# A change to a kernel

A Trainium2 kernel in Tile. Each change is traced through the code before it is run; then its result is given, and at the end why.

## The inputs

From the reference program:

~~~python
D_MODEL = 2048
BATCH = 1
SEQ = 256
DEPTH = 1
N_META = 16
EPS = 1e-6
GDN_QK_HEADS = 16
GDN_V_HEADS = 32
GDN_HEAD_DIM = 128
GDN_CONV = 4
GDN_CHUNK = 64
ATT_HEADS = 16
ATT_KV_HEADS = 2
ATT_HEAD_DIM = 128
IDX_HEADS = 16
IDX_HEAD_DIM = 128
TOPK_MAX = 256
Q_BLOCK = 128
NEG = -1e30
ROPE_THETA = 500000.0
ROPE_FRACTION = 4
D_FF = 3 * D_MODEL
FFN_CONV = 3
GDN_QK_W = GDN_QK_HEADS * GDN_HEAD_DIM
GDN_V_W = GDN_V_HEADS * GDN_HEAD_DIM
GDN_CONV_W = 2 * GDN_QK_W + GDN_V_W
ATT_Q_W = ATT_HEADS * ATT_HEAD_DIM
ATT_KV_W = ATT_KV_HEADS * ATT_HEAD_DIM
IDX_Q_W = IDX_HEADS * IDX_HEAD_DIM
IN_SPLITS = (GDN_QK_W, GDN_QK_W, GDN_V_W,
             GDN_V_W, GDN_V_HEADS, GDN_V_HEADS,
             ATT_Q_W, ATT_KV_W, ATT_KV_W,
             IDX_Q_W, IDX_HEAD_DIM, IDX_HEADS,
             D_MODEL, D_MODEL)
D_IN = sum(IN_SPLITS)
kernel_name = 'hybrid_gdn_dsa_gated_block'
_drawn_inputs = setup_inputs
def setup_inputs(seed: int = 0) -> dict:
    key = jax.random.key(seed)
    ks = jax.random.split(key, 18)
    f32 = jnp.float32
    def nrm(k, shape, scale):
        return jax.random.normal(k, shape, f32) * scale
    def gain(k, shape):
        return 1.0 + 0.05 * jax.random.normal(k, shape, f32)
    last_tap = (jnp.arange(FFN_CONV) == FFN_CONV - 1).astype(f32)[:, None]
    return {
        'x': nrm(ks[0], (BATCH, SEQ, D_MODEL), 1.0),
        'meta_tokens': nrm(ks[1], (N_META, D_MODEL), 1.0),
        'mix_pre_g': gain(ks[2], (DEPTH, D_MODEL)),
        'w_in': nrm(ks[3], (DEPTH, D_MODEL, D_IN), D_MODEL ** -0.5),
        'gdn_conv_w': nrm(ks[4], (DEPTH, GDN_CONV, GDN_CONV_W), GDN_CONV ** -0.5),
        'gdn_a_log': jnp.log(jax.random.uniform(ks[5], (DEPTH, GDN_V_HEADS), f32, 1.0, 16.0)),
        'gdn_dt_bias': nrm(ks[6], (DEPTH, GDN_V_HEADS), 0.1),
        'gdn_norm_g': gain(ks[7], (DEPTH, GDN_HEAD_DIM)),
        'w_branch_gdn': nrm(ks[8], (DEPTH, GDN_V_W, D_MODEL), GDN_V_W ** -0.5),
        'w_branch_att': nrm(ks[9], (DEPTH, ATT_Q_W, D_MODEL), ATT_Q_W ** -0.5),
        'w_out': nrm(ks[10], (DEPTH, D_MODEL, D_MODEL), D_MODEL ** -0.5),
        'mix_post_g': gain(ks[11], (DEPTH, D_MODEL)),
        'ffn_pre_g': gain(ks[12], (DEPTH, D_MODEL)),
        'w_up': nrm(ks[13], (DEPTH, D_MODEL, 2 * D_FF), D_MODEL ** -0.5),
        'ffn_conv_w': nrm(ks[14], (DEPTH, FFN_CONV, 2 * D_FF), 0.3) + last_tap,
        'ffn_conv_b': nrm(ks[15], (DEPTH, 2 * D_FF), 0.02),
        'w_down': nrm(ks[16], (DEPTH, D_FF, D_MODEL), D_FF ** -0.5),
        'ffn_post_g': gain(ks[17], (DEPTH, D_MODEL)),
    }
def setup_inputs(seed=0):
    import zlib
    import numpy as np
    out = dict(_drawn_inputs(seed))
    spreads = {}
    factors = {'gdn_dt_bias': 3.502, 'ffn_conv_b': 3.934}
    for name, (base, spread) in spreads.items():
        noise = np.random.default_rng([zlib.crc32(name.encode()), seed]).standard_normal(out[name].shape)
        drawn = base * np.exp(spread * noise) if base else spread * noise
        out[name] = __import__('jax').numpy.asarray(drawn.astype(out[name].dtype))
    for name, factor in factors.items():
        out[name] = (out[name] * factor).astype(out[name].dtype)
    return out
~~~

## The kernel

This version passes the check below. Parts that the changes do not touch are left out, as marked.

~~~python
import math
from contextlib import ExitStack
import numpy as np
import concourse.bass as bass
from concourse import mybir
F = mybir.dt.float32
FR = mybir.dt.float32r
AF = mybir.ActivationFunctionType
OP = mybir.AluOpType
AX = mybir.AxisListType
P = 128
L = 272
Q0 = 14
NQ = L - Q0
D = 2048
KT = D // P
# ... lines 17 to 21 left out
LNEXP = "natural_log_exp_and_others"
_C = dict(gq=0, gk=2048, gv=4096, gz=8192, gb=12288, ga=12320, aq=12352, ak=14400, av=14656,
          iq=14912, ik=16960, iw=17088, gate_gdn=17104, gate_att=19152)
def _w_in_units():
    a = [("misc", 0), ("ik", 0), ("ak", 0), ("ak", 1), ("av", 0), ("av", 1)]
# ... lines 27 to 35 stand in the diff
    for t in range(3):
        for i in range(16):
            a += [("ug", 16 * t + i), ("uv", 16 * t + i)]
            if t and i == 1:
                a += [("down", (t - 1, c)) for c in range(16)]
    return a + [("down", (2, c)) for c in range(16)]
# ... lines 42 to 74 left out
class Stream:
    RAW, HI, LO = 3, 5, 4
    def __init__(self, tc, ctx, w):
# ... lines 78 to 84 left out
        self.raw = ctx.enter_context(tc.tile_pool(name="wraw", bufs=self.RAW))
        self.hi_p = ctx.enter_context(tc.tile_pool(name="whi", bufs=self.HI))
        self.lo_p = ctx.enter_context(tc.tile_pool(name="wlo", bufs=self.LO))
        self.t, self.h, self.p = {}, {}, {}
        self.loaded = self.rounded = self.made = 0
    def load(self, upto):
        while self.loaded < min(upto, len(UNITS)):
            u = self.loaded
# ... lines 93 to 98 stand in the diff
    def round(self, upto):
        while self.rounded < min(upto, self.n):
            s = self.rounded
            self.h[s] = self.hi_p.tile([P, 8, P], FR, name="whi", tag="whi")
            self.nc.scalar.activation(self.h[s], self.part(s), AF.Copy)
            self.rounded += 1
    def rest(self, upto):
        while self.made < min(upto, self.n):
            s = self.made
            hi = self.h.pop(s)
            lo = self.lo_p.tile([P, 8, P], FR, name="wlo", tag="wlo")
            self.nc.vector.tensor_tensor(out=lo, in0=self.part(s), in1=hi.bitcast(F), op=OP.subtract)
            self.p[s] = (hi, lo)
            u, h = self.order[s]
            self.made += 1
            if h:
                del self.t[u]
                self.load(self.loaded + 1)
    def at(self, s):
        self.round(s + self.HI)
        self.rest(s + self.LO)
EV, PE = 0, 1
class Background:
    def __init__(self, most):
        self.q, self.most = [], most
    def add(self, g, phase=EV, post=False):
        self.q.append([g, phase, post])
    def tick(self, phase):
        n = 0
        for e in list(self.q):
            n += not e[2]
            if e[1] == phase and (e[2] or n <= self.most):
                try:
                    e[1] = next(e[0])
                except StopIteration:
                    self.q.remove(e)
    def flush(self):
        while any(e[2] for e in self.q):
            for e in [e for e in self.q if e[2]]:
                try:
                    e[1] = next(e[0])
                except StopIteration:
                    self.q.remove(e)
    def drain(self):
# ... lines 143 to 151 stand in the diff
        const = pool(ctx, "const", 1)
        dram = pool(ctx, "dram", 1, space=bass.MemoryType.DRAM)
        psg = pool(ctx, "psg", 3, space=bass.MemoryType.PSUM)
        psb = pool(ctx, "psb", 5, space=bass.MemoryType.PSUM)
        S = Stream(tc, ctx, w)
        rows = pool(ctx, "rows", 57)
        def R(name, dt=F):
            return rows.tile([P, L], dt, name=name, tag="r")
        def BP(name="bp"):
            return psb.tile([P, 512], F, name=name, tag="bp")
        def MM(o, l, r, start=True, stop=True):
            nc.tensor.matmul(o, lhsT=l, rhs=r, start=start, stop=stop)
        def TT(o, a, b, op, eng=None):
            (eng or nc.vector).tensor_tensor(out=o, in0=a, in1=b, op=op)
        def STT(o, a, s, b, op0, op1):
            nc.vector.scalar_tensor_tensor(out=o, in0=a, scalar=s, in1=b, op0=op0, op1=op1)
        def TS(o, a, s1, s2, op0, op1=None, eng=None):
            e = eng or nc.vector
            if op1 is None:
                e.tensor_scalar(out=o, in0=a, scalar1=s1, scalar2=None, op0=op0)
            else:
# ... lines 173 to 182 stand in the diff
                TT(lo, src, hi.bitcast(F), OP.subtract)
            else:
                ACT(hi, src, scale=g)
                STT(lo, src, g, hi.bitcast(F), OP.mult, OP.subtract)
        kc = const.tile([P, _nk], F, name="kc")
        pm = const.tile([P, _nm], F, name="pm")
        K = lambda n: kc[:, _K[n]]
        M = lambda n: pm[:, _M[n]]
        ident = K("ident")
        g0 = const.tile([P, KT], F, name="g0")
        one = const.tile([P, P], F, name="one")
        nc.vector.memset(one, 1.0)
# ... lines 195 to 239 stand in the diff
        free = {}
        def until(*what):
            while not done.issuperset(what):
                yield EV
        def take(**n):
            while any(free.get(k, 0) >= v for k, v in n.items()):
                yield EV
            for k in n:
                free[k] = free.get(k, 0) + 1
        def give(*ks):
# ... lines 250 to 256 stand in the diff
                bg.tick(EV)
                S.at(s)
                wh, wl = S.p.pop(s)
                for k in range(8):
                    a, b = hi[8 * h + k][:, t0:t0 + n], lo[8 * h + k][:, t0:t0 + n]
                    MM(p[:m, :n], wh[:, k, :m], a, start=first and h + k == 0, stop=False)
                    MM(p[:m, :n], wh[:, k, :m], b, start=False, stop=False)
# ... lines 264 to 269 stand in the diff
        def gemm2(posts, hi, lo, t0, n, ms=(P, P)):
            ps = [psg.tile([P, 512], F, name="acc", tag="acc") for _ in range(2)]
            for h in range(2):
# ... lines 273 to 275 left out
                for k in range(8):
                    a, b = hi[8 * h + k][:, t0:t0 + n], lo[8 * h + k][:, t0:t0 + n]
                    for (wh, wl), p, m in zip(ws, ps, ms):
                        MM(p[:m, :n], wh[:, k, :m], a, start=h + k == 0, stop=False)
                        MM(p[:m, :n], wl[:, k, :m], a, start=False, stop=False)
                    for (wh, wl), p, m in zip(ws, ps, ms):
                        MM(p[:m, :n], wh[:, k, :m], b, start=False, stop=h == 1 and k == 7)
# ... lines 283 to 290 stand in the diff
        )
        g_dram = dram.tile([32, L], F, name="g_dram")
        b_dram = dram.tile([32, L], F, name="b_dram")
# ... lines 294 to 298 left out
        att = ExitStack()
        aw = pool(att, "attw", 1)
# ... lines 301 to 309 left out
        def post_misc(p):
            s32, s64 = slice(0, 32), slice(32, 64)
            a, e = R("sa"), R("se")
# ... lines 313 to 318 stand in the diff
            ACT(e[s64], e[s64], AF.Exp, scale=-1.0)
            ACT(e[s64], e[s64], AF.Ln, bias=1.0)
# ... lines 321 to 337 left out
        def gen_misc():
            p = BP()
            parts = ((0, 128), (128, 128), (256, 16))
# ... lines 341 to 362 left out
            ACT(ng[:, 1, :], r[:, :32])
            done.add("misc")
# ... lines 365 to 375 stand in the diff
        vt = aw.tile([P, 2, 2, P], F, name="vt")
        vt3 = aw.tile([16, 2, P], F, name="vt3")
        qsp = aw.tile([P, 16, 2], F, name="qsp")
        kr, aqr = {}, {}
        score = aw.tile([P, 424], F, name="score")
# ... lines 381 to 383 left out
        madd = aw.tile([P, 416], F, name="madd")
        def post_k(name):
            def f(p):
                kr[name] = R("kr" + name)
                yield from rope(kr[name], p, 0, L)
                done.add(name)
            return f
# ... lines 391 to 397 stand in the diff
                        nc.tensor.transpose(t[:n, 128 * i:128 * i + 128], r[:, a0:a0 + n], ident)
                    yield EV
# ... lines 400 to 406 left out
        def post_iq(h):
            def f(p):
# ... lines 409 to 428 left out
                bg.add(gen())
            return f
        def gen_topk():
# ... lines 432 to 438 stand in the diff
            for _ in range((TOPK + 4) // 8):
                for i, sl in enumerate((slice(0, 148), slice(148, 424))):
                    nc.vector.max(out=m8[:, i], in_=score[:, sl])
# ... lines 442 to 444 left out
            for sl, a0, n, q0 in ((SA, 0, 144, 16), (SB, 144, 272, 144)):
                TS(madd[:, a0:a0 + n], score[:, sl], TAKEN, NEG, OP.not_equal, OP.mult)
# ... lines 447 to 453 stand in the diff
            def f(p):
                r = aqr[h] = R("aqr")
                yield from rope(r, p, Q0, NQ)
                nc.gpsimd.tensor_copy(out=qsp[:, h, :], in_=r[:, 0:2])
                if h == 15:
                    bg.add(gen_first())
                    for hh in range(16):
                        bg.add(gen_att(hh))
# ... lines 462 to 489 left out
        def gen_att(h):
# ... lines 491 to 536 left out
            MM(o[:, 130:258], vt3[:, g, :], pt3[:, 128:256], start=False)
            yield EV
            ro = R("ao")
# ... lines 540 to 546 stand in the diff
        k3_dram = dram.tile([8, 16, 16], F, name="k3_dram")
        t_dram = [dram.tile([16, 2, 4, 32, 32], F, name=f"t_dram{b}") for b in range(2)]
# ... lines 549 to 552 left out
        kq = {}
        raw = {}
# ... lines 555 to 565 stand in the diff
                yield from conv4(raw["k", h], p, 16 + h, L, 0)
            return f
        def post_gq(h):
            def f(p):
                raw["q", h] = R("qraw")
                yield from conv4(raw["q", h], p, h, NQ, 4)
                if h % 2:
                    yield EV
                    for hh in (h - 1, h):
                        ACT(raw["k", hh], raw["k", hh], AF.Silu)
                        ACT(raw["q", hh][:, :NQ], raw["q", hh][:, :NQ], AF.Silu)
                    nc.scalar.preload_act_table_set(LNEXP)
                    for hh in (h - 1, h):
                        bg.add(gen_kq(hh))
                    if h % 8 == 7:
                        bg.add(gen_inv(h // 8))
            return f
        def gen_kq(h):
            k, q = raw.pop(("k", h)), raw.pop(("q", h))
# ... lines 585 to 594 stand in the diff
            yield EV
            for t, n, _, s in both:
                TT(t[:, :n], t[:, :n], s[:, :n], OP.mult)
            del both, s, t
            while sum(("head", 2 * j + 1) not in done for j in kq) == 8:
                yield EV
            yield PE
            kq[h] = kqp.tile([P, 2, 416], F, name="kq", tag="kq")
# ... lines 603 to 619 left out
            for j in range(4):
                sl = slice(32 * j, 32 * j + 32)
# ... lines 622 to 628 stand in the diff
            pr = inv.tile([P, 32, 32], F, name="pr", tag="pr")
            tm = inv.tile([P, 32, 32], F, name="tm", tag="tm")
# ... lines 631 to 657 left out
            for n, l, kk, g, be, t in both:
                sh = [P if n == 32 else 16, n, n]
# ... lines 660 to 672 left out
            for n, l, kk, g, be, t in both:
                sh = [P if n == 32 else 16, n, n]
# ... lines 675 to 680 left out
            a3 = n3a[b] = const.tile([16, 16, 16], F, name=f"a3_{b}")
            for d in range(2):
                TT(a3[:, d::2, :], e3[:, d::2, :], kq3[:, :, 1, :], OP.mult)
# ... lines 684 to 696 stand in the diff
            nc.gpsimd.tensor_copy(out=p3, in_=t3.rearrange("p a b -> p b a"))
            nc.sync.dma_start(out=t_dram[b].rearrange("h t b j i -> (h t b) (j i)"),
                              in_=tm.rearrange("p a b -> p (a b)"))
# ... lines 700 to 702 left out
            nc.sync.dma_start(out=u3_dram[b].rearrange("h j i -> h (j i)"), in_=p3.rearrange("p a b -> p (a b)"))
            yield EV
# ... lines 705 to 711 stand in the diff
        def open_heads():
            gw.append(pool(heads, "gw", 1))
            for i in range(3):
                z = gw[0].tile([P, 2, P], F, name=f"zb{i}")
                nc.gpsimd.memset(z, 0.0)
                zb.append(z)
        def W(name, shape, bufs):
            return gw[0].tile(shape, F, name=name, tag=name, bufs=bufs)
        def post_gv(h):
            def f(p):
                raw["v", h] = R("vraw")
                yield from conv4(raw["v", h], p, 32 + h, L, 0)
            return f
# ... lines 725 to 731 stand in the diff
                        ACT(raw["v", hh], raw["v", hh], AF.Silu)
                        ACT(raw["z", hh][:, :NQ], raw["z", hh][:, :NQ], AF.Silu)
                    nc.scalar.preload_act_table_set(LNEXP)
                    for hh in (h - 1, h):
                        bg.add(gen_head(hh))
            return f
        def gen_head(h):
# ... lines 739 to 758 left out
            t0 = W("t0", [P, 2, 64], 2)
            for o, s, m, n in ((u, 0, "bd", 4), (t0, 1, "m2", 2)):
                sh = [P, 2, n, 32]
# ... lines 762 to 771 left out
            vb, vb3 = W("vb", [P, 2, P], 4), W("vb3", [16, P], 4)
            for i in range(2):
# ... lines 774 to 779 stand in the diff
            sec = (nn[:, 0:128], nn[:, 272:400])
            yield PE
            p = BP()
# ... lines 783 to 788 left out
            for r0_, s0 in ((32, 0), (96, 32)):
                sl = slice(r0_, r0_ + 32)
# ... lines 791 to 835 left out
            MM(p[:, 242:258], vb3, n3a[b][:, e, :], start=False)
            give("late")
            yield EV
# ... lines 839 to 847 stand in the diff
            yield EV
            TT(o[:, :NQ], o[:, :NQ], s[:, :NQ], OP.mult)
# ... lines 850 to 879 stand in the diff
        def reload(src, r=None):
# ... lines 881 to 895 stand in the diff
                t = [reload(spill["o"][k + e]) for e in range(2)]
                yield EV
                yield EV
                for e in range(2):
# ... lines 900 to 912 stand in the diff
                mg[c] = R("mg")
                TT(mg[c][:, :NQ], p[:, :NQ], gates.pop(("ga", c))[:, :NQ], OP.mult)
                return
                yield
            return f
        def post_bgdn(c):
            def f(p):
                t, m = gates.pop(("gg", c)), mg.pop(c)
                TT(t[:, :NQ], p[:, :NQ], t[:, :NQ], OP.mult)
                TT(m[:, :NQ], m[:, :NQ], t[:, :NQ], OP.add)
                h_, l_ = R("mh", FR), R("ml", FR)
                mh.append(h_)
                ml.append(l_)
                yield EV
# ... lines 927 to 939 stand in the diff
                pools2.append(pool(ctx, "rows2", 69))
                bg.add(gen_osplit())
# ... lines 942 to 948 stand in the diff
        xr = [R2("xr") for _ in range(16)]
        for k in range(16):
# ... lines 951 to 961 stand in the diff
                ACT(s[:, :NQ], p[:, :NQ], AF.Square)
                ACT(m[:, :NQ], p[:, :NQ], scale=M("mix_post")[:, c:c + 1])
                total(ssm[:, :NQ], c, s[:, :NQ], nc.vector if c > 12 else nc.gpsimd)
                mrows.append(m)
                return
                yield
            return f
        bg.flush()
        gemm2([post_wout(0), post_wout(1)], mh, ml, 0, NQ)
        for c in range(2, 16):
            gemm(post_wout(c), mh, ml, 0, NQ)
# ... lines 973 to 994 stand in the diff
            def f(p):
                j = c + (0 if name == "ug" else 48)
                t, y = R("t_up"), R("y_up")
# ... lines 998 to 1006 left out
                else:
                    g = half.pop(c)
                    TT(y[:, :NS], y[:, :NS], g[:, :NS], OP.mult)
                    yield EV
                    h_, l_ = acth[c], actl[c] = R2("acth", FR), R2("actl", FR)
# ... lines 1012 to 1018 stand in the diff
        def post_down(t, c):
            def f(p):
# ... lines 1021 to 1025 left out
                if t == 2:
                    s = R("sq3")
                    ACT(s[:, :NS], acc[c][:, :NS], AF.Square)
                    ACT(acc[c][:, :NS], acc[c][:, :NS], scale=M("ffn_post")[:, c:c + 1])
                    total(ss3[:, :NS], c, s[:, :NS], nc.vector if c > 12 else nc.gpsimd)
# ... lines 1031 to 1039 stand in the diff
                    bg.flush()
                ks = range(16 * t, 16 * t + 16)
                gemm(post_down(t, c), [acth[k] for k in ks], [actl[k] for k in ks], 0, NS)
# ... lines 1043 to 1048 stand in the diff
        rstd(ss3[:, :NS], ss3[:, :NS], D, NS)
        for c in range(16):
# ... lines 1051 to 1055 left out
def _pack(i):
# ... lines 1057 to 1079 left out
    prm = np.zeros((P, _nm), np.float32)
    cols = lambda a: a.reshape(-1, P).T
# ... lines 1082 to 1084 left out
    for n, s in (("gconv", "gdn_conv_w"), ("fconv", "ffn_conv_w")):
        a = f(s)[0]
        prm[:, _M[n]] = a.T.reshape(-1, P, a.shape[0]).transpose(1, 0, 2).reshape(P, -1)
# ... lines 1088 to 1094 stand in the diff
    arrays = _pack(inputs)
    nc = _bacc.Bacc("TRN2", target_bir_lowering=False, num_devices=1)
# ... lines 1097 to 1105 stand in the diff
~~~

## The check

Each version is built for the chip and then run in the instruction-level simulator with its race detector on. The run must end, and the outputs must be finite and agree with the reference within bounds. A version can fail by a data race, a semaphore race, a deadlock, NaN or inf, wrong values, a read of memory that it has not written, or a refusal by the build. The simulator fills memory that was never written with NaN and refuses most reads of bytes that still belong to an earlier tile. Tile gives a tile its slot at its first write; tiles of one tag take their slots in the order in which the code first writes them, while other ready work may be reordered; a deadlock over slots is found when the kernel is built.

## Change 1, to the kernel above

~~~diff
--- before.py
+++ after.py
@@ -27,9 +27,8 @@
     a += [("iq", h) for h in range(16)] + [("aq", h) for h in range(16)]
     kq = lambda lo: [(n, h) for h in range(lo, lo + 8) for n in ("gk", "gq")]
     vz = lambda lo: [(n, h + e) for h in range(lo, lo + 16, 2) for n in ("gv", "gz") for e in (0, 1)]
-    a += kq(0) + [("gate_att", c) for c in range(16)] + vz(0)
-    a += kq(8) + [("gate_gdn", c) for c in range(16)] + vz(16)
-    return a
+    gates = [(n, c) for n in ("gate_att", "gate_gdn") for c in range(16)]
+    return a + kq(0) + gates[:12] + vz(0) + kq(8) + gates[12:24] + vz(16) + gates[24:]
 W_IN = _w_in_units()
 def _ffn_units():
     a = []
@@ -93,6 +92,11 @@
             self.t[u] = self.raw.tile([P, KT, P], F, name="wraw", tag="wraw")
             self.nc.sync.dma_start(out=self.t[u], in_=self.w[u])
             self.loaded += 1
+    def load_half(self, u, h):
+        if not h:
+            self.t[u] = self.raw.tile([P, KT, P], F, name="wraw", tag="wraw")
+            self.loaded += 1
+        self.nc.sync.dma_start(out=self.t[u][:, 8 * h:8 * h + 8, :], in_=self.w[u, :, 8 * h:8 * h + 8, :])
     def part(self, s):
         u, h = self.order[s]
         return self.t[u][:, 8 * h:8 * h + 8, :]
@@ -143,9 +147,8 @@
         while self.q:
             self.tick(EV)
             self.tick(PE)
-def build(tc, x, meta_w, cst, prm, out, dbg=None, stop=None):
+def build(tc, x, w, cst, prm, out):
     nc = tc.nc
-    w = meta_w
     with ExitStack() as ctx:
         ctx.enter_context(tc.manual_schedule())
         pool = lambda c, n, b, **k: c.enter_context(tc.tile_pool(name=n, bufs=b, **k))
@@ -173,10 +176,6 @@
                 e.tensor_scalar(out=o, in0=a, scalar1=s1, scalar2=s2, op0=op0, op1=op1)
         def ACT(o, a, f=AF.Copy, **k):
             nc.scalar.activation(o, a, f, **k)
-        def DUMP(name, ap, shape):
-            if dbg is not None and name in dbg:
-                t = nc.dram_tensor("dbg_" + name, shape, F, kind="ExternalOutput").ap()
-                nc.gpsimd.dma_start(out=t, in_=ap)
         def split_row(hi, lo, src, g=None):
             if g is None:
                 ACT(hi, src)
@@ -195,45 +194,64 @@
         ep0 = const.tile([P, 1], F, name="ep0")
         nc.vector.memset(ep0, 1e-6)
         ones, eps = one, ep0
+        ones_r = const.tile([P, P], FR, name="oner")
+        nc.scalar.preload_act_table_set(LNEXP)
+        ACT(ones_r, one)
         start = ExitStack()
         sp_ = pool(start, "start", 1)
         xa = sp_.tile([P, KT, L], F, name="xa")
         nc.scalar.dma_start(out=g0, in_=prm[:, _M["mix_pre"]])
-        for i in range(8):
-            nc.sync.dma_start(out=xa[:, 2 * i:2 * i + 2, :], in_=x[:, 2 * i:2 * i + 2, :])
+        def load_x(a, b):
+            nc.sync.dma_start(out=xa[:, a:b, :], in_=x[:, a:b, :])
+        load_x(0, 2)
+        S.load_half(0, 0)
+        S.load_half(1, 0)
+        load_x(2, 4)
+        load_x(4, 8)
+        S.load_half(0, 1)
+        S.load_half(1, 1)
+        load_x(8, 12)
+        load_x(12, 16)
         S.load(S.RAW)
-        nc.scalar.dma_start(out=kc, in_=cst)
-        nc.scalar.dma_start(out=pm, in_=prm)
-        nc.scalar.preload_act_table_set(LNEXP)
+        nc.sync.dma_start(out=kc, in_=cst)
+        nc.sync.dma_start(out=pm, in_=prm)
+        def total(acc, c, sq, eng, first=None):
+            if c == 0 if first is None else first:
+                eng.tensor_copy(out=acc, in_=sq)
+            else:
+                TT(acc, acc, sq, OP.add, eng)
+        def split(s, n):
+            hi, lo = R("sqh", FR), R("sql", FR)
+            ACT(hi[:, :n], s[:, :n])
+            TT(lo[:, :n], s[:, :n], hi[:, :n].bitcast(F), OP.subtract, nc.gpsimd)
+            return hi[:, :n], lo[:, :n]
+        def sums(p, parts):
+            for i, a in enumerate(parts):
+                MM(p, ones_r, a, start=i == 0, stop=i == 1)
         def rstd(o, ss, n, N):
             p = BP()
             MM(p[:, :N], ones, ss)
             ACT(o, p[:, :N], AF.Ln, scale=1.0 / n, bias=eps)
             ACT(o, o, AF.Exp, scale=-0.5)
-        ss = R("ss")
-        for k in range(KT):
-            if k == 0:
-                ACT(ss, xa[:, 0, :], AF.Square)
-            else:
-                sq = R("sq")
-                ACT(sq, xa[:, k, :], AF.Square)
-                TT(ss, ss, sq, OP.add)
-            TS(xa[:, k, :], xa[:, k, :], g0[:, k:k + 1], None, OP.mult, eng=nc.gpsimd)
-        r0 = R("r0")
-        rstd(r0, ss, D, L)
-        S.round(1)
-        S.rest(1)
         xh, xl = [], []
         for k in range(KT):
-            u = R("u")
-            TT(u, xa[:, k, :], r0, OP.mult, nc.gpsimd if k % 3 == 2 else nc.vector)
             h, l = R("xh", FR), R("xl", FR)
-            split_row(h, l, u)
-            if k in (1, 3, 5, 7):
-                S.round(2 + k // 2)
-                S.rest(1 + k // 2)
+            split_row(h, l, xa[:, k, :], g0[:, k:k + 1])
+            if k in (1, 2, 9, 10):
+                S.round(S.rounded + 1)
+                S.rest(S.made + 1)
             xh.append(h)
             xl.append(l)
+        S.round(S.HI)
+        r0, ssb, odd = R("r0"), R("ssb"), []
+        for k in range(KT):
+            sq = R("sq")
+            ACT(sq, xa[:, k, :], AF.Square)
+            if k % 2:
+                odd.append(sq)
+            else:
+                total(ssb, k, sq, nc.gpsimd)
+        del sq
         start.close()
         bg = Background(5)
         done = set()
@@ -250,7 +268,7 @@
             for k in ks:
                 free[k] -= 1
         step = [0]
-        def gemm(post, hi, lo, t0, n, acc=None, first=True, last=True, m=P):
+        def gemm(post, hi, lo, t0, n, acc=None, first=True, last=True, m=P, mid=None):
             p = acc if acc is not None else psg.tile([P, 512], F, name="acc", tag="acc")
             for h in range(2):
                 s = step[0]
@@ -264,6 +282,9 @@
                     MM(p[:m, :n], wl[:, k, :m], a, start=False, stop=last and h == 1 and k == 7)
                 step[0] += 1
                 bg.tick(PE)
+                del a, b
+                if mid and not h:
+                    mid()
             if post is not None:
                 bg.add(post(p), EV, True)
             return p
@@ -283,8 +304,9 @@
                 step[0] += 2
                 S.at(step[0] - 1)
                 bg.tick(PE)
-            for f, p in zip(posts, ps):
+            for f, p in zip(posts or (), ps):
                 bg.add(f(p), EV, True)
+            return ps
         spill = dict(
             ao=dram.tile([16, P, NQ], F, name="s_ao"), ga=dram.tile([16, P, NQ], F, name="s_ga"),
             gg=dram.tile([16, P, NQ], F, name="s_gg"), o=dram.tile([32, P, NQ], F, name="s_o"),
@@ -313,6 +335,9 @@
             ea = aw.tile([P, 1], F, name="ea")
             onesr = R("onesr")
             nc.gpsimd.memset(onesr[s64, :144], 1.0)
+            t = R("sm")
+            TT(t[0:80], p[0:80, :L], r0[0:80], OP.mult)
+            p = t
             ACT(mrow[s32], p[s32, :L], AF.Exp, scale=-1.0)
             ACT(a[s64], p[s64, :L], AF.Identity, bias=M("dt")[s64])
             ACT(e[s64], a[s64], AF.Abs)
@@ -365,11 +390,11 @@
         swap = list(range(16, 32)) + list(range(16))
         def rope(dst, p, t0, n):
             sl = slice(0, 32)
-            t1 = aw.tile([32, L], F, name="ro1", tag="ro1", bufs=2)
-            t2 = aw.tile([32, L], F, name="ro2", tag="ro2", bufs=2)
-            nc.vector.stream_shuffle(out=t2[:, :n], in_=p[sl, :n], mask=swap)
-            TT(t1[:, :n], p[sl, :n], K("rc")[sl, t0:t0 + n], OP.mult)
-            ACT(dst[:, :n], p[:, :n])
+            t1 = aw.tile([32, L], F, name="ro1", tag="ro1", bufs=3)
+            t2 = aw.tile([32, L], F, name="ro2", tag="ro2", bufs=3)
+            TT(dst[:, :n], p[:, :n], r0[:, t0:t0 + n], OP.mult)
+            nc.vector.stream_shuffle(out=t2[:, :n], in_=dst[sl, :n], mask=swap)
+            TT(t1[:, :n], dst[sl, :n], K("rc")[sl, t0:t0 + n], OP.mult, nc.gpsimd)
             yield EV
             TT(t2[:, :n], t2[:, :n], K("rs")[sl, t0:t0 + n], OP.mult, nc.gpsimd)
             TT(dst[sl, :n], t1[:, :n], t2[:, :n], OP.add, nc.gpsimd)
@@ -391,7 +416,7 @@
         def post_av(g):
             def f(p):
                 r = R("avr")
-                ACT(r, p[:, :L])
+                TT(r, p[:, :L], r0, OP.mult)
                 def gen():
                     t = BP()
                     for i, (a0, n) in enumerate(((0, 128), (128, 128), (256, 16))):
@@ -432,7 +457,6 @@
             for sl, n, q0 in ((SA, 144, 16), (SB, 272, 144)):
                 nc.gpsimd.affine_select(out=score[:, sl], in_=score[:, sl], pattern=[[-1, n]],
                                         compare_op=OP.is_ge, fill=NEG, base=q0, channel_multiplier=1)
-            DUMP("score", score, (P, 424))
             yield EV
             m8 = aw.tile([P, 2, 8], F, name="m8")
             assert (TOPK + 4) % 8 == 0
@@ -447,7 +471,6 @@
                 nc.gpsimd.affine_select(out=madd[:, a0:a0 + n], in_=madd[:, a0:a0 + n], pattern=[[-1, n]],
                                         compare_op=OP.is_ge, fill=NEG, base=q0, channel_multiplier=1)
             done.add("topk")
-            DUMP("madd", madd, (P, 416))
         psp = aw.tile([16, 2, 16], F, name="psp")
         ptsp = aw.tile([16, 2, 16], F, name="ptsp")
         def post_aq(h):
@@ -540,7 +563,6 @@
             ACT(ro[:, :NQ], o[:, :NQ])
             nc.sync.dma_start(out=spill["ao"][h], in_=ro[:, :NQ])
             done.add(("att", h))
-            DUMP(f"ao{h}", ro[:, :NQ], (P, NQ))
         ckk = inv.tile([P, 8, 2, 32], F, name="ckk")
         kq3 = inv.tile([16, 8, 2, 16], F, name="kq3")
         kk_dram = dram.tile([8, 2, 4, 32, 32], F, name="kk_dram")
@@ -555,11 +577,13 @@
         def conv4(dst, p, c, n, off):
             wv = M("gconv")
             t = lambda j: wv[:, 4 * c + j:4 * c + j + 1]
-            ACT(dst[:, :n], p[:, off:off + n], scale=t(3))
+            y, a0 = R("cv"), L - n - off
+            TT(y[:, :n + off], p[:, :n + off], r0[:, a0:], OP.mult)
+            ACT(dst[:, :n], y[:, off:off + n], scale=t(3))
             yield EV
             for s in range(1, 4):
                 a = max(0, s - off)
-                STT(dst[:, a:n], p[:, a + off - s:n + off - s], t(3 - s), dst[:, a:n], OP.mult, OP.add)
+                STT(dst[:, a:n], y[:, a + off - s:n + off - s], t(3 - s), dst[:, a:n], OP.mult, OP.add)
         def post_gk(h):
             def f(p):
                 raw["k", h] = R("kraw")
@@ -585,10 +609,12 @@
             both = ((k, L, None, R("kqs")), (q, NQ, K("lnd"), R("kqs")))
             for t, n, _, s in both:
                 ACT(s[:, :n], t[:, :n], AF.Square)
+            yield EV
+            parts = [split(s, n) for t, n, _, s in both]
             for t, n, b, s in both:
                 yield PE
                 p = BP()
-                MM(p[:, :n], ones, s[:, :n])
+                sums(p[:, :n], parts.pop(0))
                 yield EV
                 ACT(s[:, :n], p[:, :n], AF.Ln, bias=eps)
                 ACT(s[:, :n], s[:, :n], AF.Exp, scale=-0.5, bias=0.0 if b is None else b)
@@ -622,7 +648,6 @@
                 for t in range(2):
                     nc.gpsimd.tensor_copy(out=ckk[sl, h % 8, t, :], in_=c[sl, 0, 272 * t + 32 * j:272 * t + 32 * j + 32])
             done.add(("kq", h))
-            DUMP(f"kq{h}", c[:, :, 14:], (P, 2, 402))
         def gen_inv(b):
             hs = slice(16 * b, 16 * b + 16)
             lm = inv.tile([P, 32, 32], F, name="lm", tag="lm")
@@ -684,13 +709,14 @@
             yield EV
             for j in range(31):
                 for n, l, r, g, be, t in both:
+                    eng = nc.vector if n == 32 else nc.gpsimd
                     if j < n - 1:
                         m = P if n == 32 else 16
                         sh = [m, n - 1 - j, j + 1]
                         o = r[:, :n - 1 - j, :j + 1]
-                        TT(o, l[:, j + 1:, j:j + 1].to_broadcast(sh), t[:, j:j + 1, :j + 1].to_broadcast(sh), OP.mult)
-                        TT(t[:, j + 1:, :j + 1], t[:, j + 1:, :j + 1], o, OP.add)
-                if j % 3 == 2:
+                        TT(o, l[:, j + 1:, j:j + 1].to_broadcast(sh), t[:, j:j + 1, :j + 1].to_broadcast(sh), OP.mult, eng)
+                        TT(t[:, j + 1:, :j + 1], t[:, j + 1:, :j + 1], o, OP.add, eng)
+                if j % 2 == 1:
                     yield EV
             yield EV
             nc.gpsimd.tensor_copy(out=pr, in_=tm.rearrange("p a b -> p b a"))
@@ -705,7 +731,6 @@
             u3[b] = const.tile([16, 16, 16], F, name=f"u3_{b}")
             nc.sync.dma_start(out=u3[b], in_=u3_dram[b].rearrange("h j i -> j h i"))
             done.add(("inv", b))
-            DUMP(f"tm{b}", tm, (P, 32, 32))
         heads = ExitStack()
         gw = []
         zb = []
@@ -725,7 +750,7 @@
         def post_gz(h):
             def f(p):
                 raw["z", h] = R("zraw")
-                ACT(raw["z", h][:, :NQ], p[:, :NQ])
+                TT(raw["z", h][:, :NQ], p[:, :NQ], r0[:, Q0:], OP.mult)
                 if h % 2:
                     yield EV
                     for hh in (h - 1, h):
@@ -774,6 +799,7 @@
                 ACT(vb[:, i], t[:, 128 * i:128 * i + 128], scale=be[:, i])
             ACT(vb3, t[:16, 256:384], scale=b3[:, h:h + 1])
             yield EV
+            yield EV
             nn, na = W("nn", [P, 416], 4), W("na", [P, 402], 4)
             TT(nn, c[:, 0, :], dc, OP.mult)
             TT(na, c[:, 1, 14:], dc[:, 14:], OP.mult, nc.gpsimd)
@@ -839,9 +865,11 @@
             o, s = R("o_h"), R("sq_h")
             ACT(s[:, :NQ], p[:, :NQ], AF.Square)
             ACT(o[:, :NQ], p[:, :NQ])
+            parts = split(s, NQ)
             yield PE
             p = BP()
-            MM(p[:, :NQ], ones, s[:, :NQ])
+            sums(p[:, :NQ], parts)
+            del parts
             yield EV
             ACT(s[:, :NQ], p[:, :NQ], AF.Ln, scale=1.0 / DH, bias=eps)
             ACT(s[:, :NQ], s[:, :NQ], AF.Exp, scale=-0.5)
@@ -850,30 +878,16 @@
             STT(o[:, :NQ], o[:, :NQ], M("gn"), z[:, :NQ], OP.mult, OP.mult)
             nc.sync.dma_start(out=spill["o"][h], in_=o[:, :NQ])
             done.add(("head", h))
-            DUMP(f"o{h}", o[:, :NQ], (P, NQ))
         def post_gate(name):
             def at(c):
                 def f(p):
                     r = R("gate")
-                    ACT(r[:, :NQ], p[:, :NQ])
+                    TT(r[:, :NQ], p[:, :NQ], r0[:, Q0:], OP.mult)
                     nc.sync.dma_start(out=spill[name][c], in_=r[:, :NQ])
                     return
                     yield
                 return f
             return at
-        posts = dict(ak=lambda g: post_k(f"ak{g}"), av=post_av,
-                     iq=post_iq, aq=post_aq, gk=post_gk, gq=post_gq, gv=post_gv, gz=post_gz,
-                     gate_att=post_gate("ga"), gate_gdn=post_gate("gg"))
-        span = dict(iq=(16, 256), aq=(Q0, NQ), gq=(Q0 - 4, NQ + 4), gz=(Q0, NQ), gate_att=(Q0, NQ), gate_gdn=(Q0, NQ))
-        gemm2([post_misc, post_k("ik")], xh, xl, 0, L, ms=(80, P))
-        for name, c in W_IN[2:]:
-            if not gw and done.issuperset(("att", h) for h in range(16)):
-                att.close()
-                open_heads()
-            t0, n = span.get(name, (0, L))
-            gemm(posts[name](c), xh, xl, t0, n)
-        assert gw
-        bg.flush()
         pools2 = []
         def R2(name, dt=F):
             return pools2[0].tile([P, L], dt, name=name, tag="r2")
@@ -881,15 +895,45 @@
             t = (r or R)("back")
             nc.sync.dma_start(out=t[:, :NQ], in_=src)
             return t
-        bg.tick(EV)
+        posts = dict(ak=lambda g: post_k(f"ak{g}"), av=post_av,
+                     iq=post_iq, aq=post_aq, gk=post_gk, gq=post_gq, gv=post_gv, gz=post_gz,
+                     gate_att=post_gate("ga"), gate_gdn=post_gate("gg"))
+        span = dict(iq=(16, 256), aq=(Q0, NQ), gq=(Q0 - 4, NQ + 4), gz=(Q0, NQ), gate_att=(Q0, NQ), gate_gdn=(Q0, NQ))
+        first = gemm2(None, xh, xl, 0, L, ms=(80, P))
+        for k in range(8):
+            total(r0, k, odd[k], nc.vector)
+        del odd
+        TT(r0, r0, ssb, OP.add)
+        first += [gemm(None, xh, xl, 0, L), gemm(None, xh, xl, 0, L, acc=BP())]
+        rstd(r0, r0, D, L)
+        for f, p in zip((post_misc, post_k("ik"), post_k("ak0"), post_k("ak1")), first):
+            bg.add(f(p), EV, True)
+        del first, p
+        for name, c in W_IN[4:]:
+            if not gw and done.issuperset(("att", h) for h in range(16)):
+                att.close()
+                open_heads()
+            t0, n = span.get(name, (0, L))
+            if (name, c) == W_IN[-3]:
+                back = [reload(spill["ao"][k]) for k in range(8)]
+            if (name, c) == W_IN[-1]:
+                break
+            gemm(posts[name](c), xh, xl, t0, n)
+        assert gw
         ah, al = [], []
-        back = [reload(spill["ao"][k]) for k in range(16)]
-        for k in range(16):
-            h_, l_ = R("ah", FR), R("al", FR)
-            split_row(h_[:, :NQ], l_[:, :NQ], back[k][:, :NQ])
-            ah.append(h_)
-            al.append(l_)
-        del back
+        def split_att(h):
+            for k in range(8 * h, 8 * h + 8):
+                xh[k] = xl[k] = None
+                h_, l_ = R("ah", FR), R("al", FR)
+                split_row(h_[:, :NQ], l_[:, :NQ], back.pop(0)[:, :NQ])
+                ah.append(h_)
+                al.append(l_)
+        def mid():
+            split_att(0)
+            back.extend(reload(spill["ao"][k]) for k in range(8, 16))
+        gemm(posts[name](c), xh, xl, t0, n, mid=mid)
+        split_att(1)
+        bg.flush()
         oh, ol = [None] * 32, [None] * 32
         def gen_osplit():
             for k in range(0, 32, 2):
@@ -900,13 +944,20 @@
                     h_, l_ = oh[k + e], ol[k + e] = R2("oh", FR), R2("ol", FR)
                     split_row(h_[:, :NQ], l_[:, :NQ], t[e][:, :NQ])
         gates = {}
-        def gate_ahead(name, c):
-            if c % 4 == 0:
-                for j in range(c, c + 4):
-                    gates[name, j] = reload(spill[name][j])
-                for j in range(c, c + 4):
-                    r = gates[name, j]
-                    ACT(r[:, :NQ], r[:, :NQ], AF.Sigmoid)
+        cols = [(n, c) for n in ("ga", "gg") for c in range(16)]
+        def gate_load(i):
+            for n, c in cols[i:i + 4]:
+                gates[n, c] = reload(spill[n][c])
+        def gate_make(i):
+            for n, c in cols[i:i + 4]:
+                r = gates[n, c]
+                ACT(r[:, :NQ], r[:, :NQ], AF.Sigmoid)
+            nc.scalar.preload_act_table_set(LNEXP)
+        def gate_ahead(i):
+            if i % 4 == 2:
+                gate_load(i + 2)
+            if i % 4 == 0:
+                gate_make(i)
         mg, mh, ml = {}, [], []
         def post_batt(c):
             def f(p):
@@ -927,13 +978,13 @@
                 ACT(h_[:, :NQ], m[:, :NQ])
                 yield EV
                 TT(l_[:, :NQ], m[:, :NQ], h_[:, :NQ].bitcast(F), OP.subtract)
-                DUMP(f"mg{c}", m[:, :NQ], (P, NQ))
-            return f
-        gate_ahead("ga", 0)
+            return f
+        gate_load(0)
         gemm2([post_batt(0), post_batt(1)], ah, al, 0, NQ)
+        gate_make(0)
         for c in range(2, 16):
-            gate_ahead("ga", c)
-            if not pools2 and (c >= 12 or done.issuperset(("head", h) for h in range(32))):
+            gate_ahead(c)
+            if not pools2 and (c >= 14 or done.issuperset(("head", h) for h in range(32))):
                 bg.drain()
                 heads.close()
                 gd.close()
@@ -942,7 +993,7 @@
             gemm(post_batt(c), ah, al, 0, NQ)
         bg.drain()
         for c in range(16):
-            gate_ahead("gg", c)
+            gate_ahead(16 + c)
             p = gemm(None, oh[:16], ol[:16], 0, NQ, last=False)
             gemm(post_bgdn(c), oh[16:], ol[16:], 0, NQ, acc=p, first=False)
         del ah, al, oh, ol
@@ -951,11 +1002,6 @@
             nc.sync.dma_start(out=xr[k][:, :NQ], in_=x[:, k, Q0:])
         mrows = []
         ssm = R2("ssm")
-        def total(acc, c, sq, eng):
-            if c == 0:
-                eng.tensor_copy(out=acc, in_=sq)
-            else:
-                TT(acc, acc, sq, OP.add, eng)
         def post_wout(c):
             def f(p):
                 m, s = R2("m"), R2("sq")
@@ -973,22 +1019,34 @@
         bg.flush()
         del mh, ml
         rstd(ssm[:, :NQ], ssm[:, :NQ], D, NQ)
-        ss2 = R("ss2")
+        S.at(step[0])
+        ss2, ss2p = R("ss2"), R("ss2p")
         h2, uh, ul = xr, [], []
+        def mixed(k):
+            m = mrows[k]
+            TT(m[:, :NQ], m[:, :NQ], ssm[:, :NQ], OP.mult, nc.gpsimd if k > 2 else nc.vector)
+            TT(h2[k][:, :NQ], m[:, :NQ], h2[k][:, :NQ], OP.add)
+        mixed(0)
         for k in range(16):
-            m = mrows[k]
-            TT(m[:, :NQ], m[:, :NQ], ssm[:, :NQ], OP.mult, nc.gpsimd if k % 2 else nc.vector)
-            TT(h2[k][:, :NQ], m[:, :NQ], h2[k][:, :NQ], OP.add)
+            if k < 15:
+                mixed(k + 1)
             h_, l_ = R("uh", FR), R("ul", FR)
             split_row(h_[:, :NQ], l_[:, :NQ], h2[k][:, :NQ], M("ffn_pre")[:, k:k + 1])
             uh.append(h_)
             ul.append(l_)
-            DUMP(f"hh{k}", h2[k][:, :NQ], (P, NQ))
-        for k in range(16):
-            s = R("sq2")
-            ACT(s[:, :NQ], h2[k][:, :NQ], AF.Square)
-            total(ss2[:, :NQ], k, s[:, :NQ], nc.gpsimd)
-        del mrows, m
+        first = gemm2(None, uh, ul, 0, NQ)
+        def squares(ks):
+            for k in ks:
+                s, e = R("sq2"), k % 3 == 2
+                ACT(s[:, :NQ], h2[k][:, :NQ], AF.Square)
+                total((ss2p if e else ss2)[:, :NQ], k, s[:, :NQ], nc.gpsimd if e else nc.vector, k in (0, 2))
+        squares(range(7))
+        first += [gemm(None, uh, ul, 0, NQ)]
+        squares(range(7, 16))
+        TT(ss2[:, :NQ], ss2[:, :NQ], ss2p[:, :NQ], OP.add)
+        first += [gemm(None, uh, ul, 0, NQ, acc=BP())]
+        rstd(ss2[:, :NQ], ss2[:, :NQ], D, NQ)
+        del mrows
         acth, actl, half = {}, {}, {}
         NS = 256
         def post_up(name, c):
@@ -1012,7 +1070,6 @@
                     ACT(h_[:, :NS], y[:, :NS])
                     yield EV
                     TT(l_[:, :NS], y[:, :NS], h_[:, :NS].bitcast(F), OP.subtract)
-                    DUMP(f"act{c}", y[:, :NS], (P, NS))
             return f
         acc = {}
         ss3 = R("ss3")
@@ -1031,9 +1088,10 @@
                 return
                 yield
             return f
-        gemm2([post_up("ug", 0), post_up("uv", 0)], uh, ul, 0, NQ)
-        rstd(ss2[:, :NQ], ss2[:, :NQ], D, NQ)
-        for name, c in _ffn_units()[2:]:
+        for (name, c), p in zip(_ffn_units(), first):
+            bg.add(post_up(name, c)(p), EV, True)
+        del first, p
+        for name, c in _ffn_units()[4:]:
             if name == "down":
                 t, c = c
                 if c == 0 and t == 2:
@@ -1043,6 +1101,8 @@
                 if c == 15:
                     for k in ks:
                         del acth[k], actl[k]
+                if (t, c) == (2, 0):
+                    nc.scalar.preload_act_table_set(LNEXP)
             else:
                 gemm(post_up(name, c), uh, ul, 0, NQ)
         bg.flush()
@@ -1088,7 +1148,7 @@
     prm[32:64, _M["dt"]] = f("gdn_dt_bias")[0][:, None]
     prm[32:64, _M["alog"]] = f("gdn_a_log")[0][:, None]
     return dict(x=x, w=w, cst=_constants(), prm=prm)
-def kernel(_dbg=None, **inputs):
+def kernel(**inputs):
     import concourse.bacc as _bacc
     import concourse.tile as _tile
     from concourse.bass_utils import run_bass_kernel_spmd as _run
@@ -1097,9 +1157,7 @@
     args = [nc.dram_tensor(f"in_{n}_dram", arrays[n].shape, F, kind="ExternalInput").ap() for n in _INS]
     out = nc.dram_tensor("out_0_dram", (KT, P, 256), F, kind="ExternalOutput").ap()
     with _tile.TileContext(nc) as tc:
-        build(tc, *args, out, dbg=_dbg)
+        build(tc, *args, out)
     r = _run(nc, [{f"in_{n}_dram": arrays[n] for n in _INS}], core_ids=[0])
-    if _dbg is not None:
-        return r.results[0]
     got = r.results[0]["out_0_dram"]
     return np.ascontiguousarray(got.reshape(D, 256).T)[None]
~~~

### Trace

1. Inventory, in diff order.
- `_w_in_units`: gates regrouped 12/12/8.
- `load_half`: half-unit DMAs into tag "wraw".
- `build` loses `dbg`, `stop` and `DUMP`.
- `ones_r` (512 B per partition); start loads split; kc and pm move to the sync queue.
- `total` moved; `split` and `sums` new, on tag "r".
- Opening norm: `xh`/`xl` come from `x*g`; `r0` comes later, from `ssb` plus `odd`.
- `gemm(mid=)`; `gemm2` returns `ps`.
- `r0` applied in post_misc, rope, av, conv4, gz and gates; ro1/ro2 bufs 2→3.
- gen_kq and gen_head: row sums by FR pairs. gen_inv: 16-wide solve on gpsimd.
- Four deferred first products; ao reloaded early; `split_att`.
- Gate pipeline over `cols`; drain threshold 12→14.
- FFN squares in two accumulators, four deferred products; last table preload.

2. Weight order. `gates` holds 32 entries. Slices [:12], [12:24], [24:] use each once, and W_IN ends in gate_gdn 8..15. W_IN[-3] is gate_gdn 13 and W_IN[-1] gate_gdn 15. At `break`, `t0, n` are already assigned, and the gemm after the loop consumes that unit. The count of units is unchanged.

3. Weight stream. `load_half(0,0)` and `(1,0)` create raw tiles and set `loaded` to 2; the second halves fill the same tiles; `S.load(3)` adds unit 2, filling three slots. The loop calls round and rest at k = 1, 2, 9, 10, so rounded = made = 4, then `S.round(5)`: five "whi", four "wlo", equal to HI and LO. A third or fourth `rest` may queue further loads, which wait for a raw slot freed by the subtraction just issued. kc and pm are ahead of those loads on sync, so their consumers do not hang on them. `self.order` is left out, but every half of units 0 to 2 has its DMA before any rounding. This closes on the `load_half` lines.

4. Is `r0` read before it is written? It is made by `R("r0")`, but first written by `total(r0, 0, odd[0], vector)`, where `first=None` gives `c == 0`, a copy. Odd columns add k = 1..7; then `TT(r0, r0, ssb, OP.add)`. `ssb` gets copy at k=0, adds at 2..14. All 16 columns are counted, from `xa` that no line scales any more. `rstd` then rewrites `r0` in place, and the four posts are added only afterwards. Startup rows: 32 + ssb + 8 odd + at most 8 even = 49, and r0 makes 50, under 57.

5. Do all consumers carry the factor? ik, ak and aq go through rope with `r0[:, t0:t0 + n]`; av by TT; gk, gv and gq by conv4. For gq, n=258, off=4, a0=10: 262 columns from 10, matching span Q0-4. For gk, a0=0, 272 columns. gz and the gates use `r0[:, 14:]`, 258 columns. misc makes `t = p*r0` on partitions 0..79 and rebinds p. The body of post_iq is left out; whether it goes through rope is not printed.

6. Operand rules. Each new multiply on VectorE takes one PSUM tensor and r0 from SBUF; the Trainium skill's PSUM page allows at most one PSUM tensor input. The moved `t1` multiply on gpsimd reads `dst`, now SBUF, as does the shuffle. `split`'s gpsimd subtract has `s` and `hi` in SBUF. The gen_inv operands on gpsimd are SBUF too. No new gpsimd line touches PSUM.

7. Opening PSUM. `gemm2` holds two of psg's three, the next gemm the third, `BP()` one of five, rstd another. Does the W_IN[4] gemm deadlock for a fourth psg slot? Its first MM comes after `bg.tick(EV)`, and post entries run regardless of `most`. post_misc reads p into `t`; each rope's first stretch reads all of p into dst. All evacuations are issued before that MM. In that one tick three ropes each hold t1 and t2 before yielding: three slots, met by `bufs=3`.

8. Numerics of `sums`: hi plus lo rebuild the square, ones_r is exact, start at i=0 and stop at i=1 make one group in a fresh BP bank. gen_kq pops `parts` in the same k, q order as its loop. Finite, and close to the fp32 product.

9. gen_inv: for n=16, r, l and t are all handled on gpsimd for every j, in step with its own chain; Pool reads only rows in the same partition, so the Q7 cores' independent progress does not matter within the chain. Tile orders the chain and the rest.

10. `mid`: after h=0 of the last gate gemm, xh/xl 0..7 have had their last reads, and `del a, b` drops the slices. `split_att(0)` writes 16 rows, pops eight `back`, and eight more are reloaded: 16 + 16 + 8 = 40 plus r0 and head rows. The second half reads only indices 8..15. The ACT splits wait on matmuls whose rounded weights were issued earlier. No cycle. The earlier eight reloads sit beside 32 + r0, leaving 16 rows for heads still running; how many run then depends on left-out yields.

11. Does gen_head start before open_heads? Attention now has 28 units, four ticks each, before the first gv, and gen_head enters only after gz 1. If `gw` were empty, `gw[0]` would fail. The yields of gen_att are left out, so this remains a risk without evidence of a fault.

12. Gate pipeline. `gate_load(0)`, `gate_make(0)` come before the tick that runs post_batt(0). At i=2 columns 4..7 load, made at i=4; at i=14 gg 0..3 load, made at i=16; i=30 slices empty. Rows at c=14: ah/al 32 plus 16 ga/mg plus 4 gg = 52; gen_osplit takes two and a transient mg one: 55 of 57. Heads unfinished at 14 would have five rows; the finish is not printed.

13. FFN. ss2 is copied at k=0, ss2p at k=2, `first` False elsewhere; both are added, then rstd. Units ug0, uv0, ug1, uv1 pair with four results, and the loop resumes at [4:]. `S.at(step[0])` leaves four pairs live, LO=4. mixed(k+1) precedes each later split. The final preload follows the flush before down 2.0.

14. Space: ro1/ro2 add 2176 B and oner 512 B; the total cannot be formed.

15. Weighing. No printed line gives a fault. The riskiest new access is r0 in every post, closed by `rstd(r0, r0, D, L)` before the `bg.add` loop. Residual risk lies in row slots and in attention finishing before the heads: a deadlock or a build failure. The forecast is a pass.

Verdict before the run: it passes the check (chance of passing: 77 in 100).

### Result

The version passed the check.

## Why change 1 passed

A near version deadlocked:

~~~text
DeadlockException: Deadlock detected!
Tile wraw_564 (needed by I-565, InstDMACopy from kernel.py::93) is waiting for a slot of tag 'wraw' (without tag= or offset=, a tile's tag is its name) of pool 'wraw' (bufs=3); all of that tag's slots are held by wraw_342, wraw_410, wraw_469.
Tile ro1_555 (needed by I-559, InstTensorTensor from kernel.py::169) is waiting for a slot of tag 'ro1' (without tag= or offset=, a tile's tag is its name) of pool 'attw' (bufs=2); all of that tag's slots are held by ro1_543, ro1_549.
[cut]
~~~

From that version to this one (the hunks that bear on the fault; 22 others are left out):

~~~diff
--- before.py
+++ after.py
@@ -394,6 +391,6 @@
         def rope(dst, p, t0, n):
             sl = slice(0, 32)
-            t1 = aw.tile([32, L], F, name="ro1", tag="ro1", bufs=2)
-            t2 = aw.tile([32, L], F, name="ro2", tag="ro2", bufs=2)
+            t1 = aw.tile([32, L], F, name="ro1", tag="ro1", bufs=3)
+            t2 = aw.tile([32, L], F, name="ro2", tag="ro2", bufs=3)
             TT(dst[:, :n], p[:, :n], r0[:, t0:t0 + n], OP.mult)
             nc.vector.stream_shuffle(out=t2[:, :n], in_=dst[sl, :n], mask=swap)
~~~

The tightest place is the tick after the four deferred products. `bg.add(f(p), EV, True)` queues `post_misc` and the posts for ik, ak0 and ak1 together, and `bg.tick(EV)` runs every post entry. Three `rope` generators therefore run up to their first `yield EV` in one tick, each having written `t1` and `t2`. Those tiles are last read by `TT(dst[sl, :n], t1[:, :n], t2[:, :n], OP.add, nc.gpsimd)`, which is issued only after that yield. So three tiles of each tag are live at once, and `bufs=3` holds them.

The near version has `bufs=2`. Its message shows ro1_555, written by InstTensorTensor I-559, waiting while ro1_543 and ro1_549 hold both slots. The third `t1` multiply is on gpsimd, ahead of the adds that would free a slot, so the wait closes on itself. The wraw wait of I-565 is likely a consequence: weights still to be used sit behind the stalled posts.

The kernel before the change also had `bufs=2`; there ik came from the first `gemm2` and ak0, ak1 from separate `gemm` calls, so ticks fell between the ropes.

The rule, that a tile of a tag with no free slot waits for a release, comes from the message; the order that makes it a cycle comes from the code. The build found it, so no program reached a chip.

The trace in hindsight. The forecast was right. Step 7 decided it: three ropes in one tick, "three slots, met by `bufs=3`", exactly the tag the near run stalls on. It did not spell out that the add freeing a slot follows the yield. The recounted sums hold: 49 and 50 rows in step 4, 28 units in step 11, 52 and 55 rows in step 12, 2176 B in step 14. Steps 5, 11 and 12 rested on left-out lines (post_iq, gen_att's yields, when the heads finish). The pass settles those doubts for the simulator: attention closes before the heads need `gw[0]`, and the row slots suffice. A chip run is not run.

To carry over. When a change defers several products and queues their posts together, count how many generators reach their first yield in one tick, and compare that with `bufs` of every tag they write before it and read last after it.
